# Adaptively modulated transformer block with attention, state-space mixing and feed-forward

A Trainium2 kernel in Tile, and a series of changes to it. Each change is traced through the code, then its result is given.

The kernel is fully unrolled: `stream` loads weight tiles on the sync queue into seven `wraw` slots, ScalarE copies out a float32r high part and VectorE subtracts to get the low part. TensorE accumulates three products per tile (high by high, high by low, low by high) in PSUM banks, and ScalarE or VectorE evacuates them. After each streamed unit `step` adds a rate to the credit of every lane and runs side jobs, so that modulation vectors (`ada`) and state-space tables (`ssm`) are built between the large products; `need` and `flush` pop jobs early where a consumer requires them. Large SBUF tags have one slot each, handed from tile to tile when all accesses of the earlier tile are done. Semaphores follow from the recorded tile accesses in code order, and `after` adds issue-order edges on one engine.

## The inputs

The reference program's inputs, by name, type and shape:

~~~text
x: float32 [1, 256, 2048]
c: float32 [1, 2048]
rel_bias: float32 [32, 8]
w_ada: float32 [1, 2048, 12288]
b_ada: float32 [1, 12288]
norm_mix_g: float32 [1, 2048]
w_in: float32 [1, 2048, 8192]
ssm_a_re: float32 [1, 64, 64]
ssm_a_im: float32 [1, 64, 64]
ssm_log_dt: float32 [1, 64]
ssm_b_re: float32 [1, 64, 64, 16]
ssm_b_im: float32 [1, 64, 64, 16]
ssm_c_re: float32 [1, 64, 16, 64]
ssm_c_im: float32 [1, 64, 16, 64]
ssm_d: float32 [1, 1024]
w_glu: float32 [1, 1024, 1024]
b_glu: float32 [1, 1024]
w_proj_ssm: float32 [1, 1024, 2048]
w_proj_attn: float32 [1, 1024, 2048]
w_out: float32 [1, 2048, 2048]
norm_mlp_g: float32 [1, 2048]
w_ff1: float32 [1, 2048, 8192]
w_ff2: float32 [1, 8192, 2048]
norm_final_g: float32 [2048]
~~~

## The kernel

This version passes the check below. Parts that the changes do not touch are left out, as marked.

~~~python
import math
from contextlib import ExitStack, nullcontext
import numpy as np
import concourse.bacc as bacc
import concourse.bass as bass
import concourse.tile as tile
from concourse import mybir
from concourse.bass_utils import run_bass_kernel_spmd as _run
from concourse.masks import make_identity
F32 = mybir.dt.float32
F32R = mybir.dt.float32r
I32 = mybir.dt.int32
AF = mybir.ActivationFunctionType
OP = mybir.AluOpType
AX = mybir.AxisListType
P = 128
S = 256
D = 2048
KT = D // P
DFF = 8192
H = 8
EPS = 1e-6
NEG = -1e30
MAGIC = 12582912.0
# ... lines 25 to 28 left out
PI1 = 6.28125
PI2 = float(np.float32(np.round((2 * math.pi - PI1) * 2.0 ** 20) / 2.0 ** 20))
PI3 = 2 * math.pi - PI1 - PI2
SIN2PI = 2.0 * math.pi * (1.0 - 2.0 ** -21)
GELU_A = math.sqrt(0.044715)
GELU_B = math.sqrt(2.0 / math.pi)
VL = 383
OFF = 300
HOT = 4000
OF1 = 3000
SR1 = .3
SR2 = 1.4
SC = 1.0
NS = 2
SL = 6
R1 = 1.65
R2 = .95
R3 = .25
RS0 = .7
RS1 = .25
RS2 = .7
GR = (4, 6, 6)
RAT = 1.5
RSS = .43
RPA = .75
RWO = .65
RM = .75
NP = 4
TW = 9
def _bucket_onehot():
    d = np.arange(256)
    nf = np.maximum(d, 1).astype(np.float32)
    large = 16 + (np.log(nf / np.float32(16)) / np.float32(math.log(8.0)) * np.float32(16)).astype(np.int32)
    b = np.where(d < 16, d, np.minimum(large, 31))
    oh = np.zeros((32, VL), np.float32)
    oh[b, 255 - d] = 1.0
    return oh
class Kern:
    def __init__(self, ctx, tc, a, out):
        self.tc, self.nc, self.a, self.out = tc, tc.nc, a, out
        e = ctx.enter_context
        self.cp = e(tc.tile_pool(name="cp", bufs=1))
        self.big = e(tc.tile_pool(name="big", bufs=1))
        self.wp = e(tc.tile_pool(name="wp", bufs=3))
        self.ps = e(tc.tile_pool(name="ps", bufs=1, space=bass.MemoryType.PSUM))
        self.dr = e(tc.tile_pool(name="dr", bufs=1, space=bass.MemoryType.DRAM))
# ... lines 75 to 79 left out
    def hot(self):
        return self.tc.high_priority(offset=HOT)
    def bank(self, name):
        return self.ps.tile([P, 512], F32, name=name, tag="mm", bufs=5)
    def aux(self, name):
        return self.ps.tile([P, 512], F32, name=name, tag="ax", bufs=3)
    def tmp(self, name):
        return self.bank(name) if self.early else self.aux(name)
    def slot(self, tag, shape, dt=F32, name=None):
        return self.big.tile(shape, dt, name=name or tag, tag=tag, bufs=1)
    def a2(self, name):
        self.ahl = self.slot("AHL", [P, KT, 2, S], F32R, name=name)
        self.ah, self.al = self.ahl[:, :, 0, :], self.ahl[:, :, 1, :]
    def after(self, ins=None):
        return self.tc.issue_after(ins.ins) if ins else nullcontext()
    def pin(self, ins):
        return self.tc.keep_in_program_order(ins)
    def lane(self, name, jobs, rate, credit=0.0):
        self.lanes[name] = [list(jobs), rate, credit]
    def step(self):
        for ln in self.lanes.values():
            ln[2] = min(ln[2] + ln[1], 3.0)
            while ln[0] and ln[2] >= 1.0:
                ln[2] -= 1.0
                ln[0].pop(0)()
    def flush(self, *names):
        for n in names or list(self.lanes):
            while self.lanes[n][0]:
                self.lanes[n][0].pop(0)()
    def load(self, src, kt, c0):
        w = self.wp.tile([P, 1024], F32, name="wraw", tag="wraw", bufs=7)
        self.last = self.nc.sync.dma_start(w, src[kt * P:(kt + 1) * P, c0:c0 + 1024])
        return w
    def split(self, hi, lo, src):
        with self.after(self.hgate):
            h = self.nc.scalar.copy(hi, src)
        with self.after(self.gate):
            s = self.nc.vector.tensor_sub(lo, src, hi.bitcast(F32))
        self.done.append((s, h))
        return s
    def stream(self, src, kts, c0, homes=None):
        for n, kt in enumerate(kts):
            with self.tc.high_priority(offset=OFF):
                w = self.load(src, kt, c0)
                if homes and n in homes:
                    hi, lo = homes[n]()
                else:
                    hi = self.wp.tile([P, 1024], F32R, name="whi", tag="whi", bufs=4)
                    lo = self.wp.tile([P, 1024], F32R, name="wlo", tag="wlo", bufs=4)
                self.gate, self.hgate = self.gates.pop(0) if self.gates else (None, None)
                self.split(hi, lo, w)
                self.gate = self.hgate = None
            yield kt, hi, lo
            self.step()
    def gemm_t(self, src, kts, c0, xh, xl, koff=0, mid=None):
        nc = self.nc
        banks = [self.bank(f"pt{b}") for b in range(4)]
        n = len(kts)
        for i, (kt, hi, lo) in enumerate(self.stream(src, kts, c0)):
            kx = kt - koff
            turn = None
            if isinstance(mid, dict):
                turn = mid[i]() if i in mid else None
            elif mid and i == n // 2:
                mid()
            for blk in range(8):
                o = banks[blk // 2][:, (blk % 2) * S:(blk % 2 + 1) * S]
                c = slice(blk * P, (blk + 1) * P)
                st, sp = i == 0 and blk % 2 == 0, i == n - 1
                with self.after(turn):
                    nc.tensor.matmul(o, hi[:, c], xh[:, kx, :], start=st, stop=False, skip_group_check=True)
                nc.tensor.matmul(o, hi[:, c], xl[:, kx, :], start=False, stop=False, skip_group_check=True)
                self.mm = nc.tensor.matmul(o, lo[:, c], xh[:, kx, :], start=False, stop=sp, skip_group_check=True)
        return banks
    def stream2(self, src, kts, c0):
        for k0 in kts[::2]:
            with self.tc.high_priority(offset=OFF):
                w = self.wp.tile([P, 1024], F32, name="wraw", tag="wraw", bufs=7)
                self.last = self.nc.sync.dma_start(
                    w.rearrange("p (k n) -> p k n", k=2),
                    src[k0 * P:(k0 + 2) * P, c0:c0 + 512].rearrange("(k p) n -> p k n", p=P))
                hi = self.wp.tile([P, 1024], F32R, name="whi", tag="whi", bufs=4)
                lo = self.wp.tile([P, 1024], F32R, name="wlo", tag="wlo", bufs=4)
                self.gate, self.hgate = self.gates.pop(0) if self.gates else (None, None)
                self.split(hi, lo, w)
                self.gate = self.hgate = None
            yield k0, hi, lo
            self.step()
    def gemm_w(self, src, kts, c0, x2):
        nc = self.nc
        banks = [self.bank(f"pw{b}") for b in range(4)]
        n = len(kts) // 2
        for i, (k0, hi, lo) in enumerate(self.stream2(src, kts, c0)):
            for b in range(4):
                for k in range(2):
                    c = slice(k * 512 + b * P, k * 512 + (b + 1) * P)
                    nc.tensor.matmul(banks[b], hi[:, c], x2[:, k0 + k].rearrange("p h s -> p (h s)"),
                                     start=i + k == 0, stop=False, skip_group_check=True)
                    self.mm = nc.tensor.matmul(banks[b][:, 0:S], lo[:, c], x2[:, k0 + k, 0, :], start=False,
                                               stop=i == n - 1 and k == 1, skip_group_check=True)
        return banks
    def homes(self, at, tags):
        st, out = {}, {}
        def pair(tag, j, n):
            if j == 0:
                st[tag] = self.slot(tag, [P, n, 2, 1024], F32R, name="w" + tag)
            return st[tag][:, j, 0], st[tag][:, j, 1]
        for tag in tags:
            n = {"VT": 2, "QT": 2, "AHL": 4}.get(tag, 1)
            for j in range(n):
                out[at] = lambda tag=tag, j=j, n=n: pair(tag, j, n)
                at += 1
        return out
    def gemm_h(self, src, kts, c0, xh, xl, homes, tail, side=3, turns=((), ())):
        nc = self.nc
        banks = [self.bank(f"pn{b}") for b in range(4)]
        n = len(kts)
        def dot(t, s, i, kt, hi, lo):
            at = [z for j, z in turns[t] if i >= j][-1:]
            o, tk, c = banks[t * 2 + s], slice(t * P, (t + 1) * P), slice(s * 512, (s + 1) * 512)
            with self.after(self.turned[at[0]] if at else last):
                nc.tensor.matmul(o, xh[:, kt, tk], hi[:, c], start=i == 0, stop=False)
            nc.tensor.matmul(o, xl[:, kt, tk], hi[:, c], start=False, stop=False)
            self.mm = nc.tensor.matmul(o, xh[:, kt, tk], lo[:, c], start=False, stop=i == n - 1)
        held, last = [], None
        for i, unit in enumerate(self.stream(src, kts, c0, homes)):
            if i == n - tail - 2:
                self.lanes["ada"][1] = 0.0
            for t in range(2):
                if t and i >= n - tail:
                    held.append((i,) + unit)
                    continue
                for s in range(2):
                    dot(t, s, i, *unit)
        last = self.mm
        yield banks
        for u in held[:tail - side]:
            for s in range(2):
                dot(1, s, *u)
        for s in range(2):
            for u in held[tail - side:]:
                dot(1, s, *u)
        yield banks
    def gemm_e(self, src, kts, c0, xh, xl, homes, koff):
        nc = self.nc
        n = len(kts)
        def dot(o, t, c, i, kt, hi, lo, last=None):
            tk, kx = slice(t * P, (t + 1) * P), kt - koff
            with self.after(last):
                nc.tensor.matmul(o, xh[:, kx, tk], hi[:, c], start=i == 0, stop=False)
            nc.tensor.matmul(o, xl[:, kx, tk], hi[:, c], start=False, stop=False)
            self.mm = nc.tensor.matmul(o, xh[:, kx, tk], lo[:, c], start=False, stop=i == n - 1)
        first = [(self.bank("pe0"), slice(0, 512)), (self.aux("pe1"), slice(512, 1024))]
        held = []
        for i, unit in enumerate(self.stream(src, kts, c0, homes)):
            held.append((i,) + unit)
            for o, c in first:
                dot(o, 0, c, *held[-1])
        last = self.mm
        yield first
        then = []
        for name, c in (("pe2", slice(0, 512)), ("pe3", slice(512, 768)), ("pe4", slice(768, 1024))):
            o = (self.aux(name) if name == "pe3" else self.bank(name))[:, 0:c.stop - c.start]
            for u in held:
                dot(o, 1, c, *u, last=last)
            then.append((o, c))
        yield then
    def gemm_n(self, src, kts, c0, xh, xl, koff=0, tail=1):
        nc = self.nc
        banks = [self.bank(f"pn{b}") for b in range(4)]
        n = len(kts)
        held, prev = [], None
        for i, unit in enumerate(self.stream(src, kts, c0)):
            u = (i,) + unit
            held.append(u)
            for t in range(2):
                if t and n - tail <= i < n - 1:
                    continue
                tk = slice(t * P, (t + 1) * P)
                for s in range(2):
                    o = banks[t * 2 + s]
                    c = slice(s * 512, (s + 1) * 512)
                    for q, kt, hi, lo in held if t else [u]:
                        kx = kt - koff
                        with self.after(prev if tail > 1 and i == n - 1 and t + s else None):
                            nc.tensor.matmul(o, xh[:, kx, tk], hi[:, c], start=q == 0, stop=False)
                            nc.tensor.matmul(o, xl[:, kx, tk], hi[:, c], start=False, stop=False)
                            self.mm = last = nc.tensor.matmul(o, xh[:, kx, tk], lo[:, c], start=False, stop=q == n - 1)
                    prev = last
                if t:
                    held = []
        return banks
    def ada_first(self, j, half, done):
        nc = self.nc
        n = 2 * (1 - j) + half
        st = {}
        def load(i):
            w = st[i] = self.wp.tile([P, 1024], F32, name="wraw", tag="wraw", bufs=7)
            with self.after(self.last):
                ld = nc.sync.dma_start(w, self.a["wan"][j, half, i])
            if self.early:
                self.last = ld
        def total(i):
            w = st.pop(i).rearrange("p (k n) -> p k n", k=4)
            if i == 0:
                st["p"] = self.aux("adap")
            p = st["p"][:, 0:256]
            with self.after(None if self.early else self.mm):
                for k in range(4):
                    q = 32 * k
                    self.adap = nc.tensor.matmul(p[q:q + 32, :], self.cz[:, 4 * i + k, :], w[:, k, :], start=i == 0,
                                                 stop=i == 3, tile_position=(0, q), skip_group_check=True)
            if i == 3:
                acc = self.s4[:, 512 + 256 * n:768 + 256 * n]
                nc.scalar.copy(acc, p)
                pc = self.tmp("adac")
                for k in range(2):
                    self.adac = nc.tensor.matmul(pc[:, k:k + 1], acc[:, k * P:(k + 1) * P], self.ones[:, 0:1],
                                                 start=True, stop=True)
                done(pc[:, 0:2])
        return [(lambda i=i: load(i), lambda i=i: total(i)) for i in range(4)]
    def ada_job(self, vec, k0, n, done):
        nc, v = self.nc, self.nc.vector
        pc = self.cp.tile([P, 2 * n], F32, name="pc", tag=f"pc{n}", bufs=3)
        st = {}
        def load(i):
            w = st[i] = self.wp.tile([P, 1024], F32, name="wraw", tag="wraw", bufs=7)
            r0 = vec * D + (k0 + i // 2) * P
            with self.after(self.last):
                ld = nc.sync.dma_start(w, self.a["wat"][r0:r0 + P, (i % 2) * 1024:(i % 2 + 1) * 1024])
            if self.early:
                self.last = ld
        def total(i):
            w = st.pop(i)
            with self.after(self.agate or (None if self.early else self.done[-1][0])):
                v.scalar_tensor_tensor(w, w, 1.0, self.cb[:, (i % 2) * 1024:(i % 2 + 1) * 1024], op0=OP.mult,
                                       op1=OP.mult, accum_out=pc[:, i:i + 1])
            if i == 2 * n - 1:
                s = self.cp.tile([P, n], F32, name="pcs", tag=f"pcs{n}", bufs=2)
                v.tensor_add(s, pc[:, 0::2], pc[:, 1::2])
                done(s)
        return [(lambda i=i: load(i), lambda i=i: total(i)) for i in range(2 * n)]
    def ahead(self, units):
        def job(i):
            if i < len(units):
                units[i][0]()
            if i:
                units[i - 1][1]()
        return [lambda i=i: job(i) for i in range(len(units) + 1)]
    def ada_bcast(self, cols, dst, gate=None):
        p = self.aux("adab")
        for i in range(4):
            with self.after(gate):
                self.nc.tensor.transpose(p[:, i * P:(i + 1) * P], cols[:, i:i + 1].to_broadcast([P, P]), self.ident)
        self.nc.scalar.copy(dst, p)
    def col(self, name, n):
        return self.cp.tile([P, n], F32, name=name, tag=name)
    def consts(self):
# ... lines 338 to 356 left out
        nc.gpsimd.memset(self.cone[:, 0:1], 0.0)
    def rows(self):
        nc, a = self.nc, self.a
        self.cols = self.col("cols", 136)
        nc.gpsimd.dma_start(self.cols, a["cols"])
        self.gmix = self.cols[:, 0:16]
        self.gmlp = self.cols[:, 16:32]
        self.bglu = self.cols[:, 32:40]
        self.bada = [self.cols[:, 40 + 16 * i:56 + 16 * i] for i in range(6)]
    def load_x(self):
        self.x = self.slot("X16", [P, 2, D], name="x")
        def piece(t, c):
            with self.after(None if self.early else self.last):
                self.nc.sync.dma_start(self.x[:, t, c], self.a["x"][0, t * P:(t + 1) * P, c])
        return [lambda t=t, c=c: piece(t, slice(c, c + 1024)) for c in (0, 1024) for t in range(2)]
    def rstd(self, ss, n, name):
        nc = self.nc
        v = self.cp.tile([P, n], F32, name=name + "v", tag=name + "v")
        s = self.cp.tile([P, n], F32, name=name + "s", tag=name + "s")
        t = self.cp.tile([P, n], F32, name=name + "t", tag=name + "t")
# ... lines 377 to 400 left out
    def make_h1(self, kts, A, B):
        nc, v = self.nc, self.nc.vector
        for ks in self.pairs(kts):
# ... lines 404 to 407 left out
            h = self.big.tile([P, 2, S], F32, name="htmp", tag="htmp", bufs=1)
# ... lines 409 to 412 left out
    def bias_prep(self):
# ... lines 414 to 416 left out
        rb = self.cp.tile([32, H], F32, name="rb", tag="rb")
# ... lines 418 to 425 left out
        self.scr = self.dr.tile([P, VL], F32, name="scr")
        nc.gpsimd.dma_start(self.scr, vec)
    def bias_load(self):
        self.tz = self.slot("S5", [P, H, S], name="tz")
        s = self.scr
        for g in range(8):
            src = bass.AP(tensor=s.tensor, offset=s.offset + 127 - 16 * g, ap=[[H * VL - 1, 16], [VL, H], [1, S]])
            self.nc.gpsimd.dma_start(self.tz[16 * g:16 * g + 16], src)
# ... lines 434 to 454 left out
    def ssm_params(self):
# ... lines 456 to 491 left out
        AB = self.col("AB", 128)
        A = AB.rearrange("p (c k j) -> p c k j", c=2, k=2)
# ... lines 494 to 522 left out
    def ssm_load(self):
        self.spar = self.s4[:, 0:96]
        self.nc.gpsimd.dma_start(self.spar, self.a["spar"][:, 0:96])
        self.d2 = self.col("d2", 32)
        self.nc.gpsimd.dma_start(self.d2, self.a["spar"][:, 96:128])
    def ssm_load_bc(self):
        self.cmp = self.slot("S5", [P, 4, 32, 16], name="cmp")
        self.ct = self.slot("RT", [P, 2, 32, 16], name="ct")
        with self.after(self.last):
            self.nc.sync.dma_start(self.cmp[:, 0:2], self.a["bt"])
        with self.after(self.last):
            self.nc.sync.dma_start(self.ct, self.a["ct"])
    def ssm_cc(self):
        self.cc = self.slot("QT", [P, 2, 32, 4, 16], name="cc")
        for i in range(2):
            self.nc.scalar.activation(self.cc[:, i, :, 0, :], self.ct[:, i], AF.Copy, scale=1.0 - 2.0 * i)
    def cmul(self, orr, oi, ar, ai, xr, xi, neg=False):
        v = self.nc.vector
        n = int(np.prod(xr.shape[2:]))
        sh = list(xr.shape)
        t1, t2 = [self.tt[:, i, 0:32 * n] for i in range(2)]
        if len(sh) == 3:
            t1, t2 = [z.rearrange("p (j q) -> p j q", q=16) for z in (t1, t2)]
            bc = lambda s: s[:, :, None].to_broadcast(sh)
# ... lines 547 to 553 left out
    def parts(self, build, part):
        ops = []
        def job(i):
            if i == 0:
                ops.extend(build(part))
            with self.after(self.done[-1][0]):
                for op in ops[2 * i:2 * i + 2]:
                    op()
        return [lambda i=i: job(i) for i in range(3)]
# ... lines 563 to 586 left out
    def ssm_build3(self, part):
        c = self.cc
        A1, A2 = [(self.Are[:, k], self.Aim[:, k]) for k in range(2)]
        if part == 0:
            return self.cmul(c[:, 0, :, 1], c[:, 1, :, 1], *A1, c[:, 0, :, 0], c[:, 1, :, 0], neg=True)
        else:
            return self.cmul(c[:, 0, :, 2:4], c[:, 1, :, 2:4], *A2, c[:, 0, :, 0:2], c[:, 1, :, 0:2], neg=True)
    def ssm_build4(self):
        nc, v = self.nc, self.nc.vector
        def diag():
            self.RT = self.slot("RT", [P, 32, 64], name="rt")
            v.tensor_mul(self.RT, self.id2[:, None, :].to_broadcast([P, 32, 64]),
                         self.d2[:, :, None].to_broadcast([P, 32, 64]))
        def spread(b):
            nr = self.tt[:, b % 2].rearrange("p (i j s c) -> p i j s c", i=2, s=4, c=16)
            for i in range(2):
                nc.scalar.copy(nr[:, i], self.cmp[:, 2 + i, 8 * b:8 * b + 8, None, :].to_broadcast([P, 8, 4, 16]))
# ... lines 604 to 618 left out
        def first():
            diag()
            spread(0)
        def rest(b):
            if b < 3:
                spread(b + 1)
            block(b)
        return [first] + [lambda b=b: rest(b) for b in range(4)]
    def ssm_builds(self):
        return ([self.ssm_load_bc] + [lambda: None] * 2 + [self.ssm_cc]
                + sum([self.parts(self.ssm_build1, i) for i in range(4)], [])
                + sum([self.parts(self.ssm_build3, i) for i in (0, 1)], [])
                + [lambda i=i, b=b: self.ssm_build2(i, b) for i in range(2) for b in range(4)] + self.ssm_build4())
    def pairs(self, kts):
        return [kts[i:i + 2] for i in range(0, len(kts), 2)]
    def make_h_t(self, x, kts):
        for ks in self.pairs(kts):
            p = self.tmp("trh")
            for k, kt in enumerate(ks):
                for t in range(2):
                    self.nc.tensor.transpose(p[:, k * S + t * P:k * S + (t + 1) * P],
                                             x[:, t, kt * P:(kt + 1) * P], self.ident)
            yield p
    def make_h(self, x, kts, A, B, pre=None):
# ... lines 643 to 645 left out
        for ks in self.pairs(kts):
            p = next(pre)
            h = self.big.tile([P, 2, S], F32, name="htmp", tag="htmp", bufs=1)
# ... lines 649 to 653 left out
    def attn1(self, h):
# ... lines 655 to 663 left out
        st = self.cp.tile([P, 6], F32, name="ast", tag="ast", bufs=2)
# ... lines 665 to 671 left out
    def attn2(self, h):
        nc = self.nc
        s, pT = self.asc[:, h % 2, 0:384], self.asc[:, h % 2, 384:768]
        p2 = self.aux("ptr")
        for i in range(3):
            nc.tensor.transpose(p2[:, i * P:(i + 1) * P], s[:, i * P:(i + 1) * P], self.ident)
        nc.scalar.copy(pT, p2[:, 0:384])
# ... lines 679 to 688 left out
        def job(*fs):
            def run():
                for f, h in fs:
                    f(h)
            return run
# ... lines 694 to 698 left out
    def hop(self, out, q):
        for j4 in range(4):
            for s in range(4):
                for h in range(2):
                    u = self.U2[64 * h + 16 * s:64 * h + 16 * s + 16, j4, :]
                    y = (self.yT if out else self.uT)[32 * j4 + 16 * h:32 * j4 + 16 * h + 16, s]
                    y = y.rearrange("p k c -> p (k c)")
                    q.dma_start(*((y, u) if out else (u, y)))
    def hop_in(self):
        self.U2 = self.slot("S4", [P, 4, 512], name="u2")
        self.hop(False, self.nc.gpsimd)
    def hop_out(self):
        self.yT = self.slot("S3", [P, 4, 8, 64], name="yT")
        self.hop(True, self.nc.gpsimd)
    def ssm_start(self):
        self.rw = self.slot("SV", [P, 4, 512], name="rw")
        self.sri = self.slot("S5", [P, 2, 2, 512], name="sri")
        self.nc.vector.memset(self.sri.rearrange("p e i (j c) -> p (e i j) c", c=64)[:, :, 0:1], 0.0)
# ... lines 717 to 726 left out
    def ssm_trig(self, b):
        nc = self.nc
        cs, sn = self.tbl[:, b % 2, 0], self.tbl[:, b % 2, 1]
        nc.scalar.activation(sn, cs, AF.Sin, scale=SIN2PI)
        nc.scalar.activation(cs, cs, AF.Abs)
        nc.scalar.activation(cs, cs, AF.Sin, scale=-2.0 * math.pi, bias=self.hpi)
# ... lines 733 to 782 left out
    def ssm_gelu(self):
        nc, v = self.nc, self.nc.vector
        for h in range(4):
            y = self.U2[:, h, :]
            t = self.big.tile([P, 512], F32, name="gt", tag="htmp", bufs=1)
# ... lines 788 to 793 left out
    def body(self):
        nc, a, v = self.nc, self.a, self.nc.vector
        with self.hot():
# ... lines 797 to 799 left out
            nc.sync.dma_start(rc, a["ccol"])
            self.ones = self.s4[:, 128:256]
            v.memset(self.ones, 1.0)
            self.eps = self.col("epsc", 1)
            v.memset(self.eps, EPS)
            nc.scalar.activation(self.col("dum0", 1), self.eps, AF.Silu)
            x = self.x = self.slot("X16", [P, KT, S], name="xt")
            for i in range(4):
                nc.sync.dma_start(x[:, 4 * i:4 * i + 4, :], a["xt"][:, 4 * i:4 * i + 4, :])
            self.cz = self.tz0[:, 1536:2048].rearrange("p (k m) -> p k m", k=KT)
            nc.gpsimd.memset(self.cz, 0.0)
            nc.scalar.activation(rc, rc, AF.Silu)
            v.tensor_copy(self.cz[:, :, 0], rc)
            self.ident = self.col("ident", P)
            make_identity(nc, self.ident)
            self.rows()
            self.ssm_load()
        self.consts()
        A1, B1 = self.col("A1", KT), self.col("B1", KT)
        A2, B2 = self.col("A2", KT), self.col("B2", KT)
        def fin_scale(vec, A, g, k0, n):
            s = slice(k0, k0 + n)
            def f(acc):
                v.tensor_add(A[:, s], acc, self.bada[vec][:, s])
                v.scalar_tensor_tensor(A[:, s], A[:, s], 1.0, g()[:, s], op0=OP.add, op1=OP.mult)
            return f
        def fin_shift(vec, B, k0, n):
            s = slice(k0, k0 + n)
            return lambda acc: v.tensor_add(B[:, s], acc, self.bada[vec][:, s])
        def mod1(k0, n):
            return (self.ada_job(1, k0, n, fin_scale(1, A1, lambda: self.gmix, k0, n))
                    + self.ada_job(0, k0, n, fin_shift(0, B1, k0, n)))
        def mod2(ch):
            return (self.ada_job(4, 4 * ch, 4, fin_scale(4, A2, lambda: self.gmlp, 4 * ch, 4))
                    + self.ada_job(3, 4 * ch, 4, fin_shift(3, B2, 4 * ch, 4)))
        groups = []
        for n in GR:
            groups.append((sum(GR[:len(groups)]), n))
        def modn(half):
            return (self.ada_first(1, half, fin_scale(1, A1, lambda: self.gmix, 2 * half, 2))
                    + self.ada_first(0, half, fin_shift(0, B1, 2 * half, 2)))
        first = modn(0)
        def run(i, j):
            for ld, tot in first[i:j]:
                ld()
                tot()
        win = a["w_in"][0]
        nf = len(first)
        with self.tc.high_priority(offset=OF1):
            self.norm1()
            self.a2("ah")
            run(0, nf)
            self.make_h1(range(0, 2), A1, B1)
            self.gates = [(None, None)] + [(None, self.done[-1][1])] * 2
            self.cb = self.col("cb", D)
            for i in range(4):
                self.ada_bcast(rc[:, 4 * i:4 * i + 4], self.cb[:, 512 * i:512 * i + 512], self.adac)
            self.ssm_params()
            self.bias_prep()
        rest = modn(1)
        def second(i):
            with self.tc.high_priority(offset=OF1):
                for ld, tot in rest[4 * i:4 * i + 4]:
                    ld()
                    tot()
                if i == 0:
                    return self.adap
                self.make_h1(range(2, 4), A1, B1)
                self.gates = self.done[-1:]
# ... lines 869 to 872 left out
        def qk_evac(i, banks, add):
            for b in range(4):
                d = self.qk[:, i, 2 * b:2 * b + 2, :]
                src = banks[b].rearrange("p (k s) -> p k s", s=S)
                if add:
                    v.tensor_add(d, d, src)
                else:
                    nc.scalar.copy(d, src)
        def v_evac(banks, add):
            for b in range(4):
                d = self.v[:, b // 2, (b % 2) * 512:(b % 2 + 1) * 512]
                if add:
                    v.tensor_add(d, d, banks[b])
                else:
                    nc.scalar.copy(d, banks[b])
# ... lines 888 to 909 left out
        def gcol(vec, ch, acc):
            s = self.cp.tile([P, 4], F32, name="gc", tag=f"gc{ch}", bufs=1)
            v.tensor_add(s, acc, self.bada[vec][:, 4 * ch:4 * ch + 4])
            return s
        def fin_g1(ch):
            def f(acc):
                g1t[ch] = gcol(2, ch, acc)
            return f
        def g1_row(ch):
            while ch not in g1t:
                self.lanes["ada"][0].pop(0)()
            if ch == 0:
                g1t["t"] = self.slot("S4", [P, D], name="g1b")
            self.ada_bcast(g1t[ch], g1t["t"][:, ch * 512:(ch + 1) * 512])
        late = self.ahead(mod2(0) + mod2(1) + sum([self.ada_job(2, 4 * ch, 4, fin_g1(ch)) for ch in range(4)], [])
                          + mod2(2) + mod2(3))
        def qkvu(which, g0, g1):
            kts = range(groups[g0][0], sum(groups[g1]))
            mid = {1: lambda: second(0), 2: lambda: second(1)} if (which, g0) == (0, 0) else (lambda: need(g1)) if g1 > g0 else None
            need(g0)
            if which < 2:
                qk_evac(which, self.gemm_t(win, kts, 1024 + 1024 * which, self.ah, self.al, mid=mid), g0)
            elif which == 2:
                v_evac(self.gemm_n(win, kts, 3072, self.ah, self.al), g0)
            elif which == 4:
                g_evac(self.gemm_t(win, kts, 4096, self.ah, self.al, mid=mid), g0)
            else:
                u_evac(self.gemm_t(win, kts, 0, self.ah, self.al), g0)
        ready = []
        def hjob(k0):
            def f():
                self.make_h1(range(k0, k0 + 2), A1, B1)
                ready.append(k0)
            return f
        def need(g):
            while 2 * len(ready) < sum(GR[1:g + 1]):
                self.lanes["ada"][0].pop(0)()
            if g:
                self.lanes["ada"][1] = R2 if g < len(GR) - 1 else R3
            if g == len(GR) - 1:
                self.lanes["ssm"][1] = SR2
        chain = [lambda: None] * 3
        for g in range(1, len(GR)):
            k0, n = groups[g]
            chain += self.ahead(mod1(k0, n)) + [hjob(k0 + i) for i in range(0, n, 2)]
        self.lane("ada", chain + late, R1)
        self.lane("ssm", [lambda: None] * SL + self.ssm_builds(), SR1, SC)
        for u in ((0, 0, 0), (1, 0, 0), (2, 0, 0), (3, 0, 0), (4, 0, 1), (3, 1, 1), (2, 1, 1), (1, 1, 1), (0, 1, 2),
                  (4, 2, 2), (3, 2, 2)):
            qkvu(*u)
        self.flush("ssm")
# ... lines 961 to 971 left out
        def scan(b):
            self.ssm_scan(b)
        def table(b):
            self.ssm_table(b)
            self.ssm_trig(b)
# ... lines 977 to 988 left out
        def to_ssm():
            self.flush("m")
            self.lane("m", bgl, RSS)
            self.lanes["ada"][1] = RS1
        for i in range(1, 4):
            if i == 3:
                self.lanes["ada"][1] = RS2
            dst, c0 = ((ga, 4096), (ga, 5120), (gb, 6144), (gb, 7168))[i]
            banks = self.gemm_t(win, range(KT), c0, self.ah, self.al, mid=to_ssm if i == 1 else None)
            for b in range(4):
                nc.scalar.copy(dst[:, (i % 2) * 8 + 2 * b:(i % 2) * 8 + 2 * b + 2, :],
                               banks[b].rearrange("p (k s) -> p k s", s=S))
        self.flush("m")
        self.lanes["ada"][1] = RPA
        def sig(t, q):
            d = t[:, 4 * q:4 * q + 4, :].rearrange("p k s -> p (k s)")
            with self.after(self.done[-1][1]):
                nc.scalar.activation(d, d, AF.Sigmoid)
        self.lane("sig", [lambda t=t, q=q: sig(t, q) for t in (gb, ga) for q in range(4)], 1.0)
        yh = self.slot("SV", [P, 8, S], F32R, name="yh")
        yl = self.slot("S5", [P, 8, S], F32R, name="yl")
        for k in range(4):
            self.split(yh[:, 2 * k:2 * k + 2], yl[:, 2 * k:2 * k + 2], self.yatt[:, 2 * k:2 * k + 2])
        def proj_attn(cg):
            banks = self.gemm_t(a["w_proj_attn"][0], range(8), cg * 1024, yh, yl)
            for b in range(4):
                d = gb[:, cg * 8 + 2 * b:cg * 8 + 2 * b + 2, :].rearrange("p k s -> p (k s)")
                v.tensor_mul(d, d, banks[b])
# ... lines 1017 to 1019 left out
        sc4 = lambda z: z.rearrange("p k (s c) -> p k s c", s=4)
        self.gate, self.hgate = self.done[-4]
        for k in range(4):
            self.split(sc4(yy[:, 0, 2 * k:2 * k + 2]), sc4(yy[:, 1, 2 * k:2 * k + 2]), yT[:, 2 * k:2 * k + 2])
        self.gate = self.hgate = None
        banks = self.gemm_t(a["w_glu"][0], range(8), 0, yy[:, 0], yy[:, 1])
        gg = self.slot("QT", [P, 2, 8, S], F32R, name="gg")
        sg = self.slot("T", [P, 4, 2, S], name="sg")
        for b in range(4):
            t = sg[:, b]
            for k in range(2):
                nc.scalar.activation(t[:, k], banks[b][:, k * S:(k + 1) * S], AF.Sigmoid,
                                     bias=self.bglu[:, 2 * b + k:2 * b + k + 1])
            s = slice(2 * b, 2 * b + 2)
# ... lines 1034 to 1047 left out
        self.lane("x", self.load_x(), .25, -.5)
        self.lane("g1", [lambda ch=ch: g1_row(ch) for ch in range(4)], .25)
        self.lanes["ada"][1] = RWO
        x1 = self.x
        xs = self.slot("S1", [P, 2, D], name="xs")
        sq = self.col("sq", 8)
        for cg in range(2):
            if cg:
                self.pin(nc.scalar.activation(self.col("dum1", 1), self.eps, AF.Sqrt))
            if cg:
                parts = self.gemm_h(a["w_out"][0], range(KT), cg * 1024, mh, ml, self.homes(
                    KT - TW, ("VT", "QT", "T", "SV", "S3", "RT", "S5")), TW,
                                    turns=((), ((KT - 3, 1),)))
                banks = next(parts)
            else:
                banks = self.gemm_n(a["w_out"][0], range(KT), cg * 1024, mh, ml)
            self.flush("x", "g1")
            def add1(t):
                with self.hot():
# ... lines 1067 to 1077 left out
        def scale2(c, t):
            o, i_ = xs[:, t, c * 512:(c + 1) * 512], x1[:, t, c * 512:(c + 1) * 512]
            return v.tensor_scalar(o, i_, rs2[t], None, op0=OP.mult)
        scaled, roots = {}, {}
        def norm2(t, turn):
# ... lines 1083 to 1097 left out
            def piece(c):
                tk = slice(t * P, (t + 1) * P)
                with self.hot():
                    h = self.big.tile([P, 4, P], F32, name="htmp", tag="htmp", bufs=1)
# ... lines 1102 to 1119 left out
        def fin_g2(ch):
            return lambda acc: self.ada_bcast(gcol(5, ch, acc), g2b[:, ch * 512:(ch + 1) * 512])
# ... lines 1122 to 1156 left out
        def final(t):
            with self.tc.high_priority(offset=(2 - t) * HOT):
                fs = self.col(f"fs{t}", 1)
                v.reduce_sum(fs, fq[:, 4 * t:4 * t + 4 + t], axis=AX.X)
                rf = self.rstd(fs, 1, f"r3{t}")
                for c in (2, 0, 3, 1):
                    cc = slice(c * 512, (c + 1) * 512)
                    o = x1[:, t, cc]
                    if c < 2:
                        nc.scalar.activation(o, o, AF.Copy, scale=rf)
                    else:
                        v.scalar_tensor_tensor(o, o, rf, gfb[:, cc], op0=OP.mult, op1=OP.mult)
                    q = nc.sync if t == 0 or c in (0, 2) else nc.scalar
                    q.dma_start(self.out[0, t * P:(t + 1) * P, cc], o)
        def last2(t, o, c, q, keep=None):
            keep = keep or (lambda ins: ins)
            d = acc[:, t, c]
            with self.hot():
                keep(v.tensor_mul(d, o, g2b[:, c]))
                keep(v.tensor_add(x1[:, t, c], x1[:, t, c], d))
                nc.scalar.activation(d, x1[:, t, c], AF.Square, accum_out=fq[:, q:q + 1])
        def ff2(g):
# ... lines 1179 to 1194 left out
            if g == 7:
                halves = self.gemm_e(w2, range(56, 64), 1024, f[:, 0], f[:, 1], self.homes(4, ("AHL",)), 56)
                for t in range(2):
                    for j, (o, c) in enumerate(next(halves)):
                        last2(t, o, slice(1024 + c.start, 1024 + c.stop), t * 4 + 2 + j, self.pin if t else None)
                    final(t)
        parts = []
        self.lanes["ada"][1] = 0.0
        for g in range(NP):
            part = self.slot(("S4", "T", "SV", "S5")[g], [P, 8, S], name="part")
            if g == 0:
                halves = self.gemm_h(w1, range(0, 8), 0, mh, ml, self.homes(4, ("VT", "QT")), 8,
                                     turns=(((5, 3),), ()))
                for t in range(2):
                    banks = next(halves)
                    for b in (2 * t, 2 * t + 1):
                        nc.scalar.copy(part[:, 2 * b:2 * b + 2, :].rearrange("p k s -> p (k s)"), banks[b])
            for i in range(2 if g else 0):
                banks = self.gemm_w(w1, range(0, 8), g * 1024 + i * 512, self.ahl)
                for b in range(4):
                    nc.scalar.copy(part[:, 4 * i + b], banks[b][:, S:2 * S])
                    v.tensor_add(part[:, 4 * i + b], part[:, 4 * i + b], banks[b][:, 0:S])
            parts.append(part)
# ... lines 1218 to 1252 left out
_INS = ["x", "rel_bias", "w_in", "w_glu", "w_proj_ssm", "w_proj_attn", "w_out", "w_ff1", "w_ff2", "norm_final_g"]
def _layouts(i):
    f = lambda n: np.asarray(i[n])[0]
    cols = [f("norm_mix_g").reshape(16, P), f("norm_mlp_g").reshape(16, P), f("b_glu").reshape(8, P),
            f("b_ada").reshape(96, P)]
    rep2 = lambda z: np.repeat(z.reshape(32, 2), 64, axis=1)
    d = np.broadcast_to(f("ssm_d").reshape(32, 2, 1, 16), (32, 2, 4, 16)).reshape(32, P)
    spar = [f("ssm_a_re").reshape(32, P), f("ssm_a_im").reshape(32, P), rep2(f("ssm_log_dt")), d]
    b = [f("ssm_b_" + s).reshape(32, 2, 64, 16).transpose(1, 2, 0, 3).reshape(P, 32, 16) for s in ("re", "im")]
    c = [f("ssm_c_" + s).reshape(32, 2, 16, 64).transpose(1, 3, 0, 2).reshape(P, 32, 16) for s in ("re", "im")]
    return {"xt": f("x").T.reshape(KT, P, S).transpose(1, 0, 2), "wat": f("w_ada").T,
            "cols": np.concatenate(cols).T, "spar": np.concatenate(spar).T,
            "ccol": f("c").reshape(KT, P).T,
            "wan": np.stack([f("w_ada")[:, j * D:j * D + 512].reshape(4, 4, P, 2, 256).transpose(3, 0, 2, 1, 4)
                             .reshape(2, 4, P, 1024) for j in (0, 1)]),
            "bt": np.stack(b, 1), "ct": np.stack(c, 1)}
def kernel(**inputs):
    nc = bacc.Bacc("TRN2", target_bir_lowering=False, num_devices=1, dynamic_dma_scratch_size=4096)
    arrays, aps = {}, {}
    host = {n: np.ascontiguousarray(inputs[n]) for n in _INS}
    host.update({n: np.ascontiguousarray(z) for n, z in _layouts(inputs).items()})
    host["onehot"] = _bucket_onehot()
    for name, arr in host.items():
        arrays[f"in_{name}_dram"] = arr
        aps[name] = nc.dram_tensor(f"in_{name}_dram", arr.shape, mybir.dt.from_np(arr.dtype),
                                   kind="ExternalInput").ap()
    out = nc.dram_tensor("out_0_dram", (1, S, D), F32, kind="ExternalOutput").ap()
    with tile.TileContext(nc, schedule_with_timeline_sim=True) as tc, ExitStack() as ctx:
        Kern(ctx, tc, aps, out).body()
    r = _run(nc, [arrays], core_ids=[0])
    return r.results[0]["out_0_dram"]
~~~

## The check

Each version is built for the chip and then run in the instruction-level simulator with its race detector on. The run must end, and the outputs must be finite and agree with the reference within bounds. A version can fail by a data race (a PSUM bank conflict among them), a semaphore race, a deadlock, NaN or inf, wrong values, a read of memory that it has not written, or a refusal by the build. The simulator fills memory that was never written with NaN and refuses most reads of bytes that still belong to an earlier tile. Tile gives a tile its slot at its first write; tiles of one tag take their slots in the order in which the code first writes them, while other ready work may be reordered; a deadlock over slots is found when the kernel is built.

## Change 1, to the kernel above

~~~diff
--- before.py
+++ after.py
@@ -146,8 +146,7 @@
                 o = banks[blk // 2][:, (blk % 2) * S:(blk % 2 + 1) * S]
                 c = slice(blk * P, (blk + 1) * P)
                 st, sp = i == 0 and blk % 2 == 0, i == n - 1
-                with self.after(turn):
-                    nc.tensor.matmul(o, hi[:, c], xh[:, kx, :], start=st, stop=False, skip_group_check=True)
+                nc.tensor.matmul(o, hi[:, c], xh[:, kx, :], start=st, stop=False, skip_group_check=True)
                 nc.tensor.matmul(o, hi[:, c], xl[:, kx, :], start=False, stop=False, skip_group_check=True)
                 self.mm = nc.tensor.matmul(o, lo[:, c], xh[:, kx, :], start=False, stop=sp, skip_group_check=True)
         return banks
@@ -190,21 +189,19 @@
                 out[at] = lambda tag=tag, j=j, n=n: pair(tag, j, n)
                 at += 1
         return out
-    def gemm_h(self, src, kts, c0, xh, xl, homes, tail, side=3, turns=((), ())):
+    def gemm_h(self, src, kts, c0, xh, xl, homes, tail, side=3, turns=((), ()), koff=0):
         nc = self.nc
         banks = [self.bank(f"pn{b}") for b in range(4)]
         n = len(kts)
         def dot(t, s, i, kt, hi, lo):
             at = [z for j, z in turns[t] if i >= j][-1:]
             o, tk, c = banks[t * 2 + s], slice(t * P, (t + 1) * P), slice(s * 512, (s + 1) * 512)
-            with self.after(self.turned[at[0]] if at else last):
-                nc.tensor.matmul(o, xh[:, kt, tk], hi[:, c], start=i == 0, stop=False)
-            nc.tensor.matmul(o, xl[:, kt, tk], hi[:, c], start=False, stop=False)
-            self.mm = nc.tensor.matmul(o, xh[:, kt, tk], lo[:, c], start=False, stop=i == n - 1)
-        held, last = [], None
+            with self.after(self.turned[at[0]] if at else None):
+                nc.tensor.matmul(o, xh[:, kt - koff, tk], hi[:, c], start=i == 0, stop=False)
+            nc.tensor.matmul(o, xl[:, kt - koff, tk], hi[:, c], start=False, stop=False)
+            self.mm = nc.tensor.matmul(o, xh[:, kt - koff, tk], lo[:, c], start=False, stop=i == n - 1)
+        held = []
         for i, unit in enumerate(self.stream(src, kts, c0, homes)):
-            if i == n - tail - 2:
-                self.lanes["ada"][1] = 0.0
             for t in range(2):
                 if t and i >= n - tail:
                     held.append((i,) + unit)
~~~

The change drops the issue-order edges on `turn` in `gemm_t` and `last` in `gemm_h`, gives `gemm_h` a `koff`, and stops zeroing the `ada` rate near its tail. Two things are to be checked: whether the held `dot` matmuls follow their banks' `start` matmuls in order, and whether `ada` jobs issued in that tail get `wraw` slots without a cycle of waits.

`gemm_h` gives every (t, s) its own bank, `banks[t * 2 + s]`. For `w_out` at `cg` 1, n is 16 and `tail` is 9, so banks 2 and 3 take units 0 to 6 in the loop, 7 to 12 from `held[:tail - side]`, then 13 to 15. In the feed-forward call all eight units are held, unit 0 first. Accesses to one bank are serialized in code order without `last` or `turn`, so `start=i == 0` comes first. By the Trainium skill's page "PSUM — Partial Sum Buffer" that matmul clears the bank's bits and the rest add. With `koff=0` the index is unchanged.

The deleted test fired at unit 5, so eleven more steps run `ada` jobs. `ahead` loads tile i, then totals tile i - 1. At `RWO = .65` the next job follows within two steps of this stream, so at most three more `wraw` tiles come between a load and its reader; a load left over at the stream's end holds one of the seven slots. Units 7 to 15 have nine homes, so none of them keeps a `whi` or `wlo` slot. The edges to `self.last` and `self.done[-1][0]` point to earlier code, and no cycle closes.

Verdict: it passes the check.

Result: the version passed the check.

## Change 2, to the kernel above

~~~diff
--- before.py
+++ after.py
@@ -36,23 +36,24 @@
 OFF = 300
 HOT = 4000
 OF1 = 3000
-SR1 = .3
+SR1 = .7
 SR2 = 1.4
 SC = 1.0
 NS = 2
-SL = 6
-R1 = 1.65
+SL = 3
+R1 = 1.8
 R2 = .95
 R3 = .25
 RS0 = .7
 RS1 = .25
 RS2 = .7
 GR = (4, 6, 6)
+PP = ((), (3, 4), ())
 RAT = 1.5
 RSS = .43
 RPA = .75
-RWO = .65
-RM = .75
+RWO = .55
+RM = .55
 NP = 4
 TW = 9
 def _bucket_onehot():
@@ -203,8 +204,6 @@
             self.mm = nc.tensor.matmul(o, xh[:, kt, tk], lo[:, c], start=False, stop=i == n - 1)
         held, last = [], None
         for i, unit in enumerate(self.stream(src, kts, c0, homes)):
-            if i == n - tail - 2:
-                self.lanes["ada"][1] = 0.0
             for t in range(2):
                 if t and i >= n - tail:
                     held.append((i,) + unit)
@@ -272,6 +271,7 @@
     def ada_first(self, j, half, done):
         nc = self.nc
         n = 2 * (1 - j) + half
+        cz = self.cz if half < 2 else self.cz2
         st = {}
         def load(i):
             w = st[i] = self.wp.tile([P, 1024], F32, name="wraw", tag="wraw", bufs=7)
@@ -287,17 +287,23 @@
             with self.after(None if self.early else self.mm):
                 for k in range(4):
                     q = 32 * k
-                    self.adap = nc.tensor.matmul(p[q:q + 32, :], self.cz[:, 4 * i + k, :], w[:, k, :], start=i == 0,
+                    self.adap = nc.tensor.matmul(p[q:q + 32, :], cz[:, 4 * i + k, :], w[:, k, :], start=i == 0,
                                                  stop=i == 3, tile_position=(0, q), skip_group_check=True)
             if i == 3:
-                acc = self.s4[:, 512 + 256 * n:768 + 256 * n]
-                nc.scalar.copy(acc, p)
-                pc = self.tmp("adac")
+                st["acc"] = (self.s4[:, 512 + 256 * n:768 + 256 * n] if half < 2 else
+                             self.rt0[:, 1536 + 256 * j:1792 + 256 * j])
+                nc.scalar.copy(st["acc"], p)
+                if half < 2:
+                    spread()
+        def spread():
+            pc = self.tmp("adac")
+            with self.after(None if half < 2 else self.mm):
                 for k in range(2):
-                    self.adac = nc.tensor.matmul(pc[:, k:k + 1], acc[:, k * P:(k + 1) * P], self.ones[:, 0:1],
-                                                 start=True, stop=True)
-                done(pc[:, 0:2])
-        return [(lambda i=i: load(i), lambda i=i: total(i)) for i in range(4)]
+                    self.adac = nc.tensor.matmul(pc[:, k:k + 1], st["acc"][:, k * P:(k + 1) * P],
+                                                 (self.ones if half < 2 else self.one)[:, 0:1], start=True, stop=True)
+            done(pc[:, 0:2])
+        units = [(lambda i=i: load(i), lambda i=i: total(i)) for i in range(4)]
+        return units if half < 2 else units + [(lambda: None, spread)]
     def ada_job(self, vec, k0, n, done):
         nc, v = self.nc, self.nc.vector
         pc = self.cp.tile([P, 2 * n], F32, name="pc", tag=f"pc{n}", bufs=3)
@@ -527,7 +533,7 @@
         self.nc.gpsimd.dma_start(self.d2, self.a["spar"][:, 96:128])
     def ssm_load_bc(self):
         self.cmp = self.slot("S5", [P, 4, 32, 16], name="cmp")
-        self.ct = self.slot("RT", [P, 2, 32, 16], name="ct")
+        self.ct = self.rt0[:, 0:1024].rearrange("p (i j c) -> p i j c", i=2, c=16)
         with self.after(self.last):
             self.nc.sync.dma_start(self.cmp[:, 0:2], self.a["bt"])
         with self.after(self.last):
@@ -810,6 +816,11 @@
             nc.gpsimd.memset(self.cz, 0.0)
             nc.scalar.activation(rc, rc, AF.Silu)
             v.tensor_copy(self.cz[:, :, 0], rc)
+            self.rt0 = self.slot("RT", [P, 2048], name="rt0")
+            self.cz2 = self.rt0[:, 1024:1536].rearrange("p (k m) -> p k m", k=KT)
+            self.one = self.col("one", 1)
+            v.memset(self.one, 1.0)
+            nc.gpsimd.tensor_copy(self.cz2, self.cz)
             self.ident = self.col("ident", P)
             make_identity(nc, self.ident)
             self.rows()
@@ -838,6 +849,9 @@
         def modn(half):
             return (self.ada_first(1, half, fin_scale(1, A1, lambda: self.gmix, 2 * half, 2))
                     + self.ada_first(0, half, fin_shift(0, B1, 2 * half, 2)))
+        def modp(q, k0):
+            return (self.ada_first(1, q, fin_scale(1, A1, lambda: self.gmix, k0, 2))
+                    + self.ada_first(0, q, fin_shift(0, B1, k0, 2)))
         first = modn(0)
         def run(i, j):
             for ld, tot in first[i:j]:
@@ -925,7 +939,7 @@
                           + mod2(2) + mod2(3))
         def qkvu(which, g0, g1):
             kts = range(groups[g0][0], sum(groups[g1]))
-            mid = {1: lambda: second(0), 2: lambda: second(1)} if (which, g0) == (0, 0) else (lambda: need(g1)) if g1 > g0 else None
+            mid = {1: lambda: second(0), 2: lambda: second(1)} if (which, g0) == (0, 0) else {groups[g1][0] - kts[0]: lambda: need(g1)} if g1 > g0 else None
             need(g0)
             if which < 2:
                 qk_evac(which, self.gemm_t(win, kts, 1024 + 1024 * which, self.ah, self.al, mid=mid), g0)
@@ -951,7 +965,11 @@
         chain = [lambda: None] * 3
         for g in range(1, len(GR)):
             k0, n = groups[g]
-            chain += self.ahead(mod1(k0, n)) + [hjob(k0 + i) for i in range(0, n, 2)]
+            rows = mod1(k0, n - 2 * len(PP[g]))
+            cols = sum([modp(2 + sum(PP, ()).index(q), 2 * q) for q in PP[g]], [])
+            units = [u for _, _, u in sorted([((i + .5) / len(z), m, u) for m, z in enumerate((rows, cols))
+                                              for i, u in enumerate(z)], key=lambda e: e[:2])]
+            chain += self.ahead(units) + [hjob(k0 + i) for i in range(0, n, 2)]
         self.lane("ada", chain + late, R1)
         self.lane("ssm", [lambda: None] * SL + self.ssm_builds(), SR1, SC)
         for u in ((0, 0, 0), (1, 0, 0), (2, 0, 0), (3, 0, 0), (4, 0, 1), (3, 1, 1), (2, 1, 1), (1, 1, 1), (0, 1, 2),
@@ -1263,8 +1281,8 @@
     return {"xt": f("x").T.reshape(KT, P, S).transpose(1, 0, 2), "wat": f("w_ada").T,
             "cols": np.concatenate(cols).T, "spar": np.concatenate(spar).T,
             "ccol": f("c").reshape(KT, P).T,
-            "wan": np.stack([f("w_ada")[:, j * D:j * D + 512].reshape(4, 4, P, 2, 256).transpose(3, 0, 2, 1, 4)
-                             .reshape(2, 4, P, 1024) for j in (0, 1)]),
+            "wan": np.stack([f("w_ada")[:, j * D:(j + 1) * D].reshape(4, 4, P, 8, 256).transpose(3, 0, 2, 1, 4)
+                             [[0, 1, *sum(PP, ())]].reshape(-1, 4, P, 1024) for j in (0, 1)]),
             "bt": np.stack(b, 1), "ct": np.stack(c, 1)}
 def kernel(**inputs):
     nc = bacc.Bacc("TRN2", target_bir_lowering=False, num_devices=1, dynamic_dma_scratch_size=4096)
~~~

The change moves part of group 1's modulation sums to matmuls in `ada_first`, places `ct`, `cz2` and their accumulators in `rt0`, and retimes the lanes and `need`. Two things are to be checked: whether every access to `rt0` precedes `diag`'s first write of the next `RT` tile, and whether the `wan` blocks chosen by `PP` match the columns that `modp` fills.

`rt0` holds `ct` in elements 0 to 1023, `cz2` in 1024 to 1535 and two accumulators up to 2047. `PP` puts both `modp` calls in group 1: 8 row units and 20 column units give 29 `ahead` jobs, all in front of the group's three `hjob`s. In `(4, 0, 1)`, `mid` calls `need(1)` at index 4, after 16 + 4 = 20 steps, and pops whatever is left up to the last of those `hjob`s. `diag` is `ssm` job 3 + 4 + 12 + 6 + 8 + 1 = 34, while 20 steps give 1.0 + 20 × .7 = 15 credits. `ssm_cc`, which reads `ct`, is job 7 of the same lane. Every access to `rt0` therefore stands before `diag`.

`reshape(4, 4, P, 8, 256)` cuts each vector into eight blocks; block b covers column tiles 2b and 2b + 1. The index list is 0, 1, 3, 4, so `modp(2, 6)` reads block 3 and fills 6 and 7, and `modp(3, 8)` reads block 4 and fills 8 and 9. `mod1(4, 2)` fills 4 and 5, and group 2's rows fill 10 to 15. Blocks and columns agree.

Verdict: it passes the check.

Result: the version passed the check.

## Change 3, on top of change 2

~~~diff
--- before.py
+++ after.py
@@ -36,19 +36,18 @@
 OFF = 300
 HOT = 4000
 OF1 = 3000
-SR1 = .7
+SR1 = .3
 SR2 = 1.4
 SC = 1.0
 NS = 2
-SL = 3
-R1 = 1.8
+SL = 6
+R1 = 1.65
 R2 = .95
 R3 = .25
 RS0 = .7
 RS1 = .25
 RS2 = .7
 GR = (4, 6, 6)
-PP = ((), (3, 4), ())
 RAT = 1.5
 RSS = .43
 RPA = .75
@@ -198,11 +197,11 @@
         def dot(t, s, i, kt, hi, lo):
             at = [z for j, z in turns[t] if i >= j][-1:]
             o, tk, c = banks[t * 2 + s], slice(t * P, (t + 1) * P), slice(s * 512, (s + 1) * 512)
-            with self.after(self.turned[at[0]] if at else last):
+            with self.after(self.turned[at[0]] if at else None):
                 nc.tensor.matmul(o, xh[:, kt, tk], hi[:, c], start=i == 0, stop=False)
             nc.tensor.matmul(o, xl[:, kt, tk], hi[:, c], start=False, stop=False)
             self.mm = nc.tensor.matmul(o, xh[:, kt, tk], lo[:, c], start=False, stop=i == n - 1)
-        held, last = [], None
+        held = []
         for i, unit in enumerate(self.stream(src, kts, c0, homes)):
             for t in range(2):
                 if t and i >= n - tail:
@@ -210,7 +209,6 @@
                     continue
                 for s in range(2):
                     dot(t, s, i, *unit)
-        last = self.mm
         yield banks
         for u in held[:tail - side]:
             for s in range(2):
@@ -222,10 +220,9 @@
     def gemm_e(self, src, kts, c0, xh, xl, homes, koff):
         nc = self.nc
         n = len(kts)
-        def dot(o, t, c, i, kt, hi, lo, last=None):
+        def dot(o, t, c, i, kt, hi, lo):
             tk, kx = slice(t * P, (t + 1) * P), kt - koff
-            with self.after(last):
-                nc.tensor.matmul(o, xh[:, kx, tk], hi[:, c], start=i == 0, stop=False)
+            nc.tensor.matmul(o, xh[:, kx, tk], hi[:, c], start=i == 0, stop=False)
             nc.tensor.matmul(o, xl[:, kx, tk], hi[:, c], start=False, stop=False)
             self.mm = nc.tensor.matmul(o, xh[:, kx, tk], lo[:, c], start=False, stop=i == n - 1)
         first = [(self.bank("pe0"), slice(0, 512)), (self.aux("pe1"), slice(512, 1024))]
@@ -234,13 +231,12 @@
             held.append((i,) + unit)
             for o, c in first:
                 dot(o, 0, c, *held[-1])
-        last = self.mm
         yield first
         then = []
         for name, c in (("pe2", slice(0, 512)), ("pe3", slice(512, 768)), ("pe4", slice(768, 1024))):
             o = (self.aux(name) if name == "pe3" else self.bank(name))[:, 0:c.stop - c.start]
             for u in held:
-                dot(o, 1, c, *u, last=last)
+                dot(o, 1, c, *u)
             then.append((o, c))
         yield then
     def gemm_n(self, src, kts, c0, xh, xl, koff=0, tail=1):
@@ -939,7 +935,7 @@
                           + mod2(2) + mod2(3))
         def qkvu(which, g0, g1):
             kts = range(groups[g0][0], sum(groups[g1]))
-            mid = {1: lambda: second(0), 2: lambda: second(1)} if (which, g0) == (0, 0) else {groups[g1][0] - kts[0]: lambda: need(g1)} if g1 > g0 else None
+            mid = {1: lambda: second(0), 2: lambda: second(1)} if (which, g0) == (0, 0) else (lambda: need(g1)) if g1 > g0 else None
             need(g0)
             if which < 2:
                 qk_evac(which, self.gemm_t(win, kts, 1024 + 1024 * which, self.ah, self.al, mid=mid), g0)
@@ -965,10 +961,11 @@
         chain = [lambda: None] * 3
         for g in range(1, len(GR)):
             k0, n = groups[g]
-            rows = mod1(k0, n - 2 * len(PP[g]))
-            cols = sum([modp(2 + sum(PP, ()).index(q), 2 * q) for q in PP[g]], [])
-            units = [u for _, _, u in sorted([((i + .5) / len(z), m, u) for m, z in enumerate((rows, cols))
-                                              for i, u in enumerate(z)], key=lambda e: e[:2])]
+            rows, cols = mod1(k0, n - 2), modp(g + 1, k0 + n - 2)
+            units = []
+            while rows or cols:
+                units += rows[:2] + cols[:1]
+                rows, cols = rows[2:], cols[1:]
             chain += self.ahead(units) + [hjob(k0 + i) for i in range(0, n, 2)]
         self.lane("ada", chain + late, R1)
         self.lane("ssm", [lambda: None] * SL + self.ssm_builds(), SR1, SC)
@@ -1282,7 +1279,7 @@
             "cols": np.concatenate(cols).T, "spar": np.concatenate(spar).T,
             "ccol": f("c").reshape(KT, P).T,
             "wan": np.stack([f("w_ada")[:, j * D:(j + 1) * D].reshape(4, 4, P, 8, 256).transpose(3, 0, 2, 1, 4)
-                             [[0, 1, *sum(PP, ())]].reshape(-1, 4, P, 1024) for j in (0, 1)]),
+                             [[0, 1, 4, 7]].reshape(4, 4, P, 1024) for j in (0, 1)]),
             "bt": np.stack(b, 1), "ct": np.stack(c, 1)}
 def kernel(**inputs):
     nc = bacc.Bacc("TRN2", target_bir_lowering=False, num_devices=1, dynamic_dma_scratch_size=4096)
~~~

The change gives groups 1 and 2 one `modp` block each, restores earlier lane rates and the `n // 2` call of `need`, and drops the `last` edges. Two things are to be checked: whether group 2's accesses to `rt0` precede `diag`'s first write of the next `RT` tile, and whether `hjob` writes each `ah` and `al` column before `gemm_t` reads it.

Each group now has 16 row units and 10 column units, hence 27 `ahead` jobs followed by three `hjob`s. Group 2's last use of `rt0` is its final `spread`, in front of that group's `hjob`s. `need(2)` is called in `(0, 1, 2)` at index `n // 2` = 6, after 16 + 10 + 18 + 6 = 50 steps, and pops whatever is left of them. `diag` is `ssm` job 6 + 4 + 12 + 6 + 8 + 1 = 37; at `SR1` .3 the lane has 1.0 + 15 = 16 credits by then, and `SR2` is set only at the end of `need(2)`. The accesses precede `diag`.

`hjob(4)` is `ada` job 3 + 27 + 1 = 31. `(4, 0, 1)` reads column 4 at index 4, after 20 steps; 19 steps at 1.65 give 31.35 credits, so columns 4 and 5 are already written. By index 5, 21 steps give 34.65 credits, so jobs 32 and 33 have written columns 6 to 9, and `need(1)` has nothing left to pop. In `(0, 1, 2)` index 6 is column 10, and `need(2)` runs before its matmuls. Without the `last` edges, each bank still accumulates in code order.

Verdict: it passes the check.

Result: the version passed the check.

## Change 4, on top of change 2

~~~diff
--- before.py
+++ after.py
@@ -40,8 +40,8 @@
 SR2 = 1.4
 SC = 1.0
 NS = 2
-SL = 3
-R1 = 1.8
+SL = 6
+R1 = 1.65
 R2 = .95
 R3 = .25
 RS0 = .7
@@ -939,7 +939,7 @@
                           + mod2(2) + mod2(3))
         def qkvu(which, g0, g1):
             kts = range(groups[g0][0], sum(groups[g1]))
-            mid = {1: lambda: second(0), 2: lambda: second(1)} if (which, g0) == (0, 0) else {groups[g1][0] - kts[0]: lambda: need(g1)} if g1 > g0 else None
+            mid = {1: lambda: second(0), 2: lambda: second(1)} if (which, g0) == (0, 0) else (lambda: need(g1)) if g1 > g0 else None
             need(g0)
             if which < 2:
                 qk_evac(which, self.gemm_t(win, kts, 1024 + 1024 * which, self.ah, self.al, mid=mid), g0)
~~~

The change sets `SL` to 6 and `R1` to 1.65, and calls `need(g1)` at `n // 2` instead of at the first column of group `g1`. Two things are to be checked: whether `hjob` has written each `ah` and `al` column before `gemm_t` reads it, and whether every access to `rt0` precedes `diag`'s first write of the next `RT` tile.

Group 1 has 8 row units and 20 column units, so `ahead` makes 29 jobs; with three empty ones in front, `hjob(4)` is `ada` job 33. Its first consumer is `(4, 0, 1)`, with `kts` 0 to 9: column 4 is read at index 4, and `need(1)` is called at `n // 2` = 5. Before index 4 come 16 group-0 units and indices 0 to 3, which is 20 steps.

Twenty times 1.65 would be 33, but the double for `R1` lies below 1.65. These sums are exact in double, and twenty of them give 33 - 8 × 2^-52. The twentieth step starts just under 2, pops job 32, and fails `ln[2] >= 1.0`. `need(0)` pops nothing. The matmul with `xh[:, kx, :]` at kx 4 thus stands in the code before any write of that column of `ah`; `make_h1` has covered only 0 to 3.

The `rt0` place holds: its jobs end by `need(1)`, after 21 steps and 15.7 `ssm` credits, while `diag` is job 37. The product takes column 4 from unwritten memory.

Verdict: it reads memory that it has not written, or goes out of bounds.

Result: the version read memory that it had not written, or went out of bounds.

~~~text
RuntimeError: Attempt to read data for sbuf tensor ah_149 (id: 30) accessed memory that's uninitialized
~~~
